# A change to a kernel

A Trainium2 kernel in raw Bass. Each change is traced through the code before it is run; then its result is given, and at the end why.

## The inputs

From the reference program:

~~~python
D_MODEL = 1024
BATCH = 1
SEQ = 256
DEPTH = 2
HEAD_DIM = 64
ROPE_THETA = 10000.0
NORM_EPS = 1e-6
D_FF = 4 * D_MODEL
Q_BLOCK = 128
A_HEADS = D_MODEL // (2 * HEAD_DIM)
IDX_HEADS = 4
DSA_TOPK = 256
B_HEADS = D_MODEL // (2 * HEAD_DIM)
B_KV_GROUPS = 2
CMP_BLOCK = 32
CMP_STRIDE = 16
CMP_HIDDEN = 256
SLC_BLOCK = 64
SLC_TOPN = 16
WINDOW = 512
C_HEADS = D_MODEL // (2 * HEAD_DIM)
EVEN_SPLITS = (A_HEADS * HEAD_DIM, HEAD_DIM, HEAD_DIM, IDX_HEADS * HEAD_DIM, HEAD_DIM, IDX_HEADS, B_HEADS * HEAD_DIM, 6 * B_KV_GROUPS * HEAD_DIM, 3 * B_HEADS)
EVEN_IN = sum(EVEN_SPLITS)
EVEN_MIX = (A_HEADS + B_HEADS) * HEAD_DIM
ODD_MIX = C_HEADS * 2 * HEAD_DIM
ODD_IN = 3 * ODD_MIX
N_MIXERS = 2
N_POOL_LAYERS = (DEPTH + 1) // 2
N_MOBA_LAYERS = DEPTH // 2
POOL_WINDOWS = (2, 4, 8, 16)
N_POOL_GROUPS = len(POOL_WINDOWS)
POOL_GROUP = D_MODEL // N_POOL_GROUPS
N_HEADS = D_MODEL // HEAD_DIM
MOBA_BLOCK = 256
MOBA_TOPK = 3
Q_CHUNK = 128
NUM_BUCKETS = 32
EPS = 1e-6
def setup_inputs(seed=0):
    out = dict(first_inputs(seed))
    for name, value in second_inputs(seed + 1).items():
        if name != "x":
            out[name + "_2"] = value
    return out
def setup_inputs(seed=0):
    import zlib
    import numpy as np
    out = dict(_drawn_inputs(seed))
    spreads = {}
    factors = {'even_cmp_pe': 8.0,
     'odd_lambda': 8.0,
     'norm_mix_2': 8.0,
     'norm_mlp_2': 4.654,
     'pool_scale_2': 4.25,
     'norm_final_2': 7.892,
     'rel_bias_2': 4.937}
    for name, (base, spread) in spreads.items():
        noise = np.random.default_rng([zlib.crc32(name.encode()), seed]).standard_normal(out[name].shape)
        drawn = base * np.exp(spread * noise) if base else spread * noise
        out[name] = jnp.asarray(drawn.astype(out[name].dtype))
    for name, factor in factors.items():
        out[name] = (out[name] * factor).astype(out[name].dtype)
    return out
~~~

## The kernel

This version passes the check below. Parts that the changes do not touch are left out, as marked.

~~~python
import concourse.bass as bass
from concourse import mybir
from contextlib import ExitStack
import math
import numpy as np
T = 256
D = 1024
KB = D // 128
NT = T // 128
HD = 64
FF = 4 * D
EPS = 1e-6
SPLIT = 2048
# ... lines 14 to 16 left out
TOPK = min(256, T // 4)
NBLK = 15
# ... lines 19 to 21 left out
V_MIX, V_MLP, V_MIX2, V_MLP2, V_POOL, V_C, V_SUB = 0, 16, 32, 48, 64, 72, 80
V_BMOD = 81
V_PE = V_BMOD + 96
C_EARLY = C_VEC + V_PE + 32
# ... lines 26 to 37 stand in the diff
NPLAIN = 8
PLAIN_CMP, PLAIN_OUT = 8, 14
NRAW = LAST + NPLAIN
# ... lines 41 to 97 left out
def build(nc, a):
# ... lines 99 to 101 left out
    with ctx:
        def sb(name, shape, dt=fp32):
            return ctx.enter_context(nc.sbuf_tensor(name, shape, dt))
        def sem(name):
            return ctx.enter_context(nc.semaphore(name))
# ... lines 107 to 111 left out
        uh = sb("uh", [128, KB, T], f32r)
        ul = sb("ul", [128, KB, T], f32r)
# ... lines 114 to 116 left out
        qk = sb("qk", [128, 16, T])
        vo = sb("vo", [128, 2, NT, D])
        P = sb("P", [128, 4, 384])
        PT = sb("PT", [128, 2, 384])
        con = sb("con", [128, C_END])
        cb = sb("cb", [128, D])
        one_t = sb("one", [128, 1])
        modr = sb("modr", [128, 96])
        mod = sb("mod", [128, 96])
        gain = sb("gain", [128, 4, KB])
        gpool = sb("gpool", [128, KB])
# ... lines 128 to 131 left out
        rstd = sb("rstd", [128, NT])
# ... lines 133 to 135 left out
        sums = sb("sums", [128, 24, 2])
# ... lines 137 to 146 left out
        bank = [ctx.enter_context(nc.psum_tensor(f"bank{i}", [128, 512], fp32)) for i in range(8)]
        gdram = nc.dram_tensor("bias_rows", [16, 128 * 512], fp32, kind="Internal").ap()
        rdram = nc.dram_tensor("feature_rows", [5, 3, D], fp32, kind="Internal").ap()
        one = one_t[:, :]
        ident = con[:, C_ID:C_ID + 128]
        swap = con[:, C_SW:C_SW + 128]
        causal_mask = con[:, C_MASK:C_MASK + 384]
        tri = con[:, C_TRI:C_TRI + 128]
        vec = con[:, C_VEC:C_VEC + V_BMOD]
        bmod = con[:, C_VEC + V_BMOD:C_VEC + V_BMOD + 96]
        cpe = con[:, C_VEC + V_PE:C_VEC + V_PE + 32]
        v_ = vo[:, 0, :, :]
        o_ = vo[:, 1, :, :]
        stage = [qk[:, 8 * j:8 * j + 8, :].rearrange("p b n -> p (b n)").rearrange("p (r n) -> p r n", r=2)
                 for j in range(2)]
        uf = u[:, :, :].rearrange("p b n -> p (b n)")
        ut = uf.rearrange("p (t n) -> p t n", t=NT)
        un = u
        def out_part(j, hi):
            if j < 2:
                return (hh if hi else hl)[:, j, :].rearrange("p (b n) -> p b n", b=2)
# ... lines 168 to 173 stand in the diff
        hact = [work[0:30, 1, 256 * kv:256 * kv + 256] for kv in range(2)]
        htmp = [work[0:30, 0, 256 * kv:256 * kv + 256] for kv in range(2)]
        relb = work[0:32, 1, 0:16]
        hot = work[0:32, 1, 128:512]
        gmask = work[0:16, 2, 0:384]
        lamw = P[:, 0, 0:256].rearrange("p (a n) -> p a n", a=4)
        lamp = P[:, 1, 0:128].rearrange("p (a n) -> p a n", a=2)
# ... lines 181 to 183 left out
        hrep = uf[:, 0:240].rearrange("p (a n) -> p a n", a=2)
        rel = [cb[:, 0:384], cb[:, 384:768], o_[:, 0, 0:384], o_[:, 1, 0:384]]
        oT = [uf[:, c0:c0 + 512].rearrange("p (b n) -> p b n", b=2) for c0 in (512, 1024, 1536, 0)]
# ... lines 187 to 193 left out
        xs_ready, turned, un_ready, ul_ready = sem("xs_ready"), sem("turned"), sem("un_ready"), sem("ul_ready")
# ... lines 195 to 200 left out
        row_out, row_in = [sem(f"row_out{k}") for k in range(5)], [sem(f"row_in{k}") for k in range(5)]
        mod_ready = sem("mod_ready")
# ... lines 203 to 214 left out
        gate_exp = sem("gate_exp")
        d_t2, d_sw, d_add, d_v = sem("d_t2"), sem("d_sw"), sem("d_add"), sem("d_v")
        v_ps, b_v = sem("v_ps"), sem("b_v")
# ... lines 218 to 224 stand in the diff
        s_tr = {ph: sem(f"s_tr_{ph}") for ph in "edb"}
        s_pt = {ph: sem(f"s_pt_{ph}") for ph in "edb"}
        s_pv = {ph: sem(f"s_pv_{ph}") for ph in "edb"}
# ... lines 228 to 231 left out
        out_ready, out_done = sem("out_ready"), sem("out_done")
        def acc_no(e):
            return 3 * (e - 1 if e < 5 else e - 2)
# ... lines 235 to 253 stand in the diff
            return 14 * l + s - 1
        LAST_OF = {1: MLP0 - 1, 2: MLP0 + 31, 3: MLP1 - 1, 4: MLP1 + 31, 6: POOL, 7: MLP2 + 31, 8: MLP3 - 1, 9: MLP3 + 31}
        EVENT_OF_MLP = (2, 4, 7, 9)
# ... lines 257 to 266 left out
        def _(sp):
            for t in range(NT):
                sp.dma_start(x[:, t, :], a["x"][128 * t:128 * t + 128, :]).then_inc(in_x[t], 16)
                if t == 0:
                    sp.dma_start(con[:, 0:C_EARLY], a["con"][:, 0:C_EARLY]).then_inc(in_con, 16)
            for n in range(NRAW):
                if n == 2:
                    sp.dma_start(con[:, C_EARLY:], a["con"][:, C_EARLY:]).then_inc(in_late, 16)
# ... lines 275 to 280 left out
                sp.dma_start(raw[:, n % RING, 0:w], a["stream"][n, :, 0:w]).then_inc(loaded[n % RING], 16)
            for t in range(NT):
                sp.wait_ge(out_ready, 2 * t + 2)
                sp.dma_start(a["out"][128 * t:128 * t + 128, :], o_[:, t, :]).then_inc(out_done, 16)
# ... lines 285 to 288 left out
        def _(pool):
            pool.dma_start(relb, a["rel_bias"]).then_inc(in_misc, 16)
            pool.dma_start(hot, a["hot"]).then_inc(in_misc, 16)
            pool.dma_start(gmask, a["gmask"]).then_inc(in_misc, 16)
# ... lines 293 to 296 left out
            def rows_to(k, n=1):
                pool.wait_ge(row_sb, k + 1)
                pool.dma_start(rdram[k, 0:n, :].rearrange("n (b p) -> b n p", p=128), rowb[:, 0:n, :]).then_inc(row_out[k], 16)
            def row_from(k, dst, n=0):
                pool.wait_ge(row_out[k], 16)
                pool.dma_start(dst, rdram[k, n, :].partition_broadcast(128)).then_inc(row_in[k], 16)
            pool.wait_ge(e_add, 1)
            pool.wait_ge(ul_ready, ul_no(1, 0))
            for c in range(4):
                src = qk[64 * (c % 2):64 * (c % 2) + 64, KC + c // 2, :]
                pool.dma_start(kc2[0:64, c, :], src).then_inc(kc2_in, 16)
                pool.dma_start(kc2[64:128, c, 0:T - 1], src[:, 1:T]).then_inc(kc2_in, 16)
            pool.wait_ge(e_add, 5)
            pool.dma_start(qk[64:128, KA, :], qk[0:64, KA, :]).then_inc(ki_in, 16)
            pool.dma_start(qk[0:64, KI, :], qk[64:128, KI, :]).then_inc(ki_in, 16)
            rows_to(0)
            pool.wait_ge(s_max["e"], 8)
            row_from(0, cb[:, :])
            pool.wait_ge(bias_sb, 1)
            for m in range(3):
# ... lines 317 to 322 left out
                                       gb[h:h + 1, :].unsqueeze(1).to_broadcast([1, 128, 384])).then_inc(bias_out, 16)
                    pool.wait_ge(used, LAST_OF[3] + 1)
                else:
# ... lines 326 to 337 stand in the diff
                        pool.wait_ge(x_ready, x_no(6, 1, 1))
                        row_from(2, gateb)
                    if g >= 2:
# ... lines 341 to 343 left out
            pool.wait_ge(ul_ready, ul_no(8, 0))
            for h in range(16):
                if h >= 8:
                    pool.wait_ge(s_max["b"], h - 7)
                pool.dma_start(hank[:, h % 8, :], bass.AP(gdram.tensor, 128 * 512 * h + 127, [[511, 128], [1, T]]))\
                    .then_inc(h_in[h % 8], 16)
                if h == 7:
                    rows_to(3)
                    row_from(3, cb[:, :])
            pool.wait_ge(used, LAST_OF[8] + 1)
            pool.dma_start(fing, a["fin_g2"].partition_broadcast(128)).then_inc(in_fin, 16)
            rows_to(4)
            row_from(4, gateb)
        @block.scalar
        def _(act):
            split = [0]
            achain = [0]
            def hi_upto(m):
                while split[0] <= min(m, LAST - 1):
                    c = split[0]
                    n = raw_index(c)
                    act.wait_ge(loaded[n % RING], loaded_value(n))
                    if c >= RING:
                        act.wait_ge(used, c - RING + 1)
                    w = width_of(c)
                    nc.scalar.activation(whi[:, c % RING, 0:w], raw[:, n % RING, 0:w], ACT.Copy).then_inc(hi_ready, 1)
                    split[0] += 1
            def deviation(e, tiles=(0, 1), halves=(0, 1)):
                for t in tiles:
                    for h in halves:
                        if e == 0:
                            act.wait_ge(in_x[t], 16)
                        else:
                            act.wait_ge(x_ready, x_no(e, t, h))
                        nc.scalar.activation(o_[:, t, 512 * h:512 * h + 512], x[:, t, 512 * h:512 * h + 512], ACT.Square,
                                             accum_out=ss[:, 2 * t + h:2 * t + h + 1]).then_inc(ss_ready, 1)
                    if h == 1:
                        act.wait_ge(ss_ready, ss_no(e, t, 1))
                        act.wait_ge(bias_ready, std_no(e, t))
                        nc.scalar.activation(std[:, t:t + 1], ss[:, 2 * t + 1:2 * t + 2], ACT.Sqrt, scale=1.0 / D,
                                             bias=bias[:, t:t + 1]).then_inc(std_ready, 1)
            def upper(e, t, g, shift=None, out=None):
                ts = slice(128 * t, 128 * t + 128)
                for b in range(KB):
                    if b % 2 == 0:
                        act.wait_ge(turned, turned_no(e, t) + b // 2 + 1)
                    c = 256 * (b % 2) + 128 * t
                    src = bank[turn_of(e)[b // 2]][:, c:c + 128]
                    dst = (un if out is None else out)[:, b, ts]
                    if shift is None:
                        nc.scalar.activation(dst, src, ACT.Copy, scale=g[:, b:b + 1]).then_inc(un_ready, 1)
                    else:
                        nc.scalar.activation(dst, src, ACT.Identity, scale=g[:, b:b + 1],
                                             bias=shift[:, b:b + 1]).then_inc(un_ready, 1)
            def mlp(l):
                m0 = MLPS[l]
                for t in range(NT):
                    hi_upto(m0 + 2 + t)
                    if t == 0:
                        act.wait_ge(tm_ps, l + 1)
                    else:
                        act.wait_ge(used, m0 + 2)
                    nc.scalar.activation(work[:, t, :], bank[t][:, :], ACT.Relu).then_inc(tm_relu, 1)
# ... lines 407 to 413 stand in the diff
                    nc.scalar.activation(hh[:, s, :], bank[2 + s][:, :], ACT.Copy).then_inc(hh_done, 1)
                hi_upto(m0 + 5)
                for s in range(2, 16):
# ... lines 417 to 420 left out
                    hi_upto(m0 + up_idx(s) + 4)
# ... lines 422 to 424 left out
                    hi_upto(m0 + dn_idx(s - 2) + 4)
            def pair_exps(ph, p):
                for c in range(2):
                    n = 2 * p + c
                    act.wait_ge(s_max[ph], n + 1)
                    for t, (c0, c1) in enumerate(((0, 128), (128, 384))):
                        ins = nc.scalar.activation(P[:, n % 4, c0:c1], P[:, n % 4, c0:c1], ACT.Exp, bias=nmax[:, n, t:t + 1],
                                                   scale=-1.0, accum_out=sums[:, n, t:t + 1])
                    ins.then_inc(s_exp[ph], 1)
            def turned_copy(ph, p, c):
# ... lines 435 to 440 left out
                nc.scalar.activation(PT[:, p % 2 if ph == "d" else c, :], bank[5][:, 0:384], ACT.Copy).then_inc(s_pt[ph], 1)
# ... lines 442 to 448 left out
            def turned_columns(k, n=1):
                act.wait_ge(row_ps, k + 1)
                if k:
                    act.wait_ge(row_out[k - 1], 16)
                nc.scalar.activation(rowb[:, 0:n, :], bank[6][0:8, 0:128 * n].rearrange("p (n f) -> p n f", n=n), ACT.Copy)\
                    .then_inc(row_sb, 1)
# ... lines 455 to 472 left out
            for t in range(NT):
# ... lines 474 to 477 left out
                nc.scalar.activation(v_[:, t, 0:VT], bank[t][:, 0:VT], ACT.Copy).then_inc(vt_ready, 1)
            act.wait_ge(vt_ready, NT)
            nc.scalar.activation(gates[:, :, :], v_[:, :, VT_GATE:VT], ACT.Exp, scale=-1.0).then_inc(gate_exp, 1)
            for i, q in E_UNITS:
                if (i, q) in E_SWAP:
# ... lines 483 to 486 left out
                    if b0 == KA:
                        nc.scalar.activation(qk[0:64, KA, :], b[0:64, 0, :], ACT.Copy)
                        nc.scalar.activation(qk[64:128, KI, :], b[64:128, 0, :], ACT.Copy).then_inc(e_add, 1)
                    else:
                        nc.scalar.activation(qk[:, b0:b0 + 2, :], b, ACT.Copy).then_inc(e_add, 1)
# ... lines 492 to 499 left out
                if (i, q) in E_TAKE:
# ... lines 501 to 505 left out
                    nc.scalar.activation(oT[c], bank[7][:, :].rearrange("p (b n) -> p b n", b=2), ACT.Copy).then_inc(e_oc, 1)
# ... lines 507 to 526 left out
            def value_copy(h, t, base, m, done):
# ... lines 528 to 531 left out
                nc.scalar.activation(v_[:, t, 512 * h:512 * h + 512], bank[t][:, :], ACT.Copy).then_inc(done, 1)
# ... lines 533 to 553 left out
            for i, q in QUARTERS:
# ... lines 555 to 558 left out
                if q == 1 and 1 <= i <= 12 and MIXER[i - 1][0] == "f":
# ... lines 560 to 562 left out
                    nc.scalar.activation(qk[:, 2 * j:2 * j + 2, :], bank[k][:, :].rearrange("p (b n) -> p b n", b=2), ACT.Copy)\
# ... lines 564 to 568 left out
                if (i, q) in VALUE_AT["d"] and VALUE_AT["d"][i, q] % 2:
                    j = VALUE_AT["d"][i, q] // 2
                    act.wait_ge(s_pv["d"], 2 * j + 2)
                    nc.scalar.activation(uf[:, 0:512], bank[7][:, :], ACT.Square).then_inc(r_sq, 1)
# ... lines 573 to 575 left out
                    pair_exps("d", SCORE_AT["d"][i, q])
                hi_beside(DIFF, i, q)
            for t in range(NT):
# ... lines 579 to 599 stand in the diff
                upper(7, t, gain[:, 2, :], mod[:, 48:56])
            hi_upto(MOBA + 3)
            for i, q in QUARTERS:
                if (i, q) in ((1, 3), (9, 3)):
                    value_copy(i // 8, 0, 2, MOBA + i, b_v)
                elif (i, q) in ((2, 0), (10, 0)):
                    value_copy(i // 8, 1, 2, MOBA + i - 1, b_v)
                    if i == 2:
                        turned_columns(3)
                if q == 0 and 1 <= i <= 12 and MIXER[i - 1][0] == "f":
# ... lines 610 to 612 left out
                    nc.scalar.activation(qk[:, 2 * j:2 * j + 2, :], b, ACT.Copy, scale=HD ** -0.5 if j < 4 else 1.0)\
# ... lines 614 to 621 left out
            act.wait_ge(mod_ready, 3)
# ... lines 623 to 628 left out
        def _(dve):
            split = [0]
            chain = [0]
            def link(ins):
                chain[0] += 1
                ins.then_inc(dchain, 1)
                dve.wait_ge(dchain, chain[0])
            def lo_upto(m):
                while split[0] <= min(m, LAST - 1):
                    c = split[0]
                    w = width_of(c)
                    dve.wait_ge(hi_ready, c + 1)
                    nc.vector.tensor_tensor(wlo[:, c % RING, 0:w], raw[:, raw_index(c) % RING, 0:w],
                                            whi[:, c % RING, 0:w].bitcast(fp32), ALU.subtract).then_inc(lo_ready, 1)
                    split[0] += 1
            def residual(e, tiles=(0, 1), halves=(0, 1), gate=None):
                for t in tiles:
                    for h in halves:
                        i = x_no(e, t, h) - x_no(e, 0, 0) if e not in (4, 5) else 2 * t + h
                        if i < 3:
                            dve.wait_ge(acc_ready, acc_no(e) + i + 1)
                        elif e == 1:
                            dve.wait_ge(plain_used, NPLAIN)
                        else:
                            dve.wait_ge(used, LAST_OF[e] + 1)
                        xs = x[:, t, 512 * h:512 * h + 512]
                        if gate is None:
                            nc.vector.tensor_tensor(xs, bank[acc_of(e)[2 * t + h]][:, :], xs, ALU.add).then_inc(x_ready, 1)
                        else:
                            link(nc.vector.tensor_tensor(work[:, i, :], bank[acc_of(e)[2 * t + h]][:, :],
                                                         gate[:, 512 * h:512 * h + 512], ALU.mult))
                            nc.vector.tensor_tensor(xs, work[:, i, :], xs, ALU.add).then_inc(x_ready, 1)
            def inverse(e, t):
                dve.wait_ge(ss_ready, ss_no(e, t, 0))
                nc.vector.tensor_scalar(bias[:, t:t + 1], ss[:, 2 * t:2 * t + 1], 1.0 / D, EPS, ALU.mult, ALU.add)\
                    .then_inc(bias_ready, 1)
                dve.wait_ge(std_ready, std_no(e, t))
                link(nc.vector.reciprocal(rstd[:, t:t + 1], std[:, t:t + 1]))
            def scaled(e, t):
                inverse(e, t)
                for q in range(4):
                    c = slice(256 * q, 256 * q + 256)
                    nc.vector.tensor_scalar(o_[:, t, c], x[:, t, c], rstd[:, t:t + 1], None, ALU.mult).then_inc(xs_ready, 1)
            def gained(e, t, out, done):
                for h in range(2):
                    c = slice(512 * h, 512 * h + 512)
                    nc.vector.scalar_tensor_tensor(out=out[:, t, c], in0=x[:, t, c], scalar=rstd[:, t:t + 1],
                                                   in1=fing[:, c], op0=ALU.mult, op1=ALU.mult).then_inc(done, 1)
            def lower(e, t):
                ts = slice(128 * t, 128 * t + 128)
                for q in range(4):
                    b = slice(2 * q, 2 * q + 2)
                    dve.wait_ge(un_ready, un_no(e, t) + 2 * q + 2)
                    link(nc.vector.tensor_copy(uh[:, b, ts], un[:, b, ts]))
                    nc.vector.tensor_tensor(ul[:, b, ts], un[:, b, ts], uh[:, b, ts].bitcast(fp32), ALU.subtract)                        .then_inc(ul_ready, 1)
            def add_and_norm(e, gate=None):
                for t in range(NT):
                    residual(e, (t,), gate=gate)
                    scaled(e, t)
                    lower(e, t)
            def mlp(l):
# ... lines 690 to 703 left out
                if l == 0:
                    dve.wait_ge(row_in[0], 16)
                for s in range(2, 16):
# ... lines 707 to 715 left out
                    nc.vector.tensor_tensor(hl[:, s % 2, :], work[:, 2 + s % 2, :], hh[:, s % 2, :].bitcast(fp32),
                                            ALU.subtract).then_inc(hl_done, 1)
                    lo_upto(m0 + dn_idx(s - 2) + 4)
            def mod_vectors(m):
                dve.wait_ge(st_done[0], 8 * (m + 1))
                dve.wait_ge(st_done[1], 8 * (m + 1))
                link(nc.vector.tensor_tensor(mod[:, 32 * m:32 * m + 32], modr[:, 32 * m:32 * m + 32],
                                             bmod[:, 32 * m:32 * m + 32], ALU.add))
                def scaled_gain(i, sc, g):
                    return nc.vector.scalar_tensor_tensor(out=gain[:, i, :], in0=mod[:, sc:sc + 8], scalar=1.0,
                                                          in1=vec[:, g:g + 8], op0=ALU.add, op1=ALU.mult)
                if m == 0:
                    scaled_gain(0, 8, V_MIX2)
                    ins = nc.vector.tensor_tensor(gpool[:, :], mod[:, 16:24], vec[:, V_POOL:V_POOL + 8], ALU.mult)
                elif m == 1:
                    scaled_gain(1, 32, V_MLP2)
                    ins = scaled_gain(2, 56, V_MIX2 + 8)
                else:
                    ins = scaled_gain(3, 80, V_MLP2 + 8)
                ins.then_inc(mod_ready, 1)
# ... lines 736 to 784 left out
            def rope_in_place(b, q, r, n=2):
                cs = con[:, (C_COSQ if q else C_COS):][:, 0:T].unsqueeze(1).to_broadcast([128, n, T])
                sn = con[:, (C_SINQ if q else C_SIN):][:, 0:T].unsqueeze(1).to_broadcast([128, n, T])
                src = b[:, 0:256 * n].rearrange("p (b n) -> p b n", b=n)
# ... lines 789 to 804 left out
            nc.vector.tensor_reduce(lam[:, 0:2], lamp[:, :, :], AX.X, ALU.add).then_inc(lam_in, 1)
# ... lines 806 to 808 left out
            nc.vector.tensor_tensor(cact[:, :], cact[:, :], vec[:, V_C:V_C + 8], ALU.mult).then_inc(col_ready, 1)
# ... lines 810 to 814 left out
            nc.vector.tensor_tensor(gb[:, :], bank[6][0:16, 0:384], gmask, ALU.add).then_inc(bias_sb, 1)
# ... lines 816 to 846 left out
            def blocks_of_keys():
                dve.wait_ge(kc2_in, 128)
                for c in range(4):
                    kv, g = c // 2, c % 2
                    src = bass.AP(kc2.tensor, kc2.offset + c * T, [list(kc2.ap[0]), [2, 16], [16, NBLK]])
# ... lines 852 to 855 left out
            def gelu_in(kv, b):
                dve.wait_ge(g_sq, kv + 1)
                link(nc.vector.tensor_scalar(htmp[kv], hact[kv], 0.044715, 1.0, ALU.mult, ALU.add))
                nc.vector.tensor_tensor(htmp[kv], b, htmp[kv], ALU.mult).then_inc(g_in, 1)
            def gelu(kv, b):
                dve.wait_ge(g_th, kv + 1)
                link(nc.vector.tensor_scalar(hact[kv], hact[kv], 1.0, 0.5, ALU.add, ALU.mult))
                nc.vector.tensor_tensor(hact[kv], b, hact[kv], ALU.mult).then_inc(h_act, 1)
# ... lines 864 to 878 left out
            def compressed_values():
                dve.wait_ge(vc_ps, 1)
                nc.vector.tensor_tensor(vbd[0:CW, :, :], bank[1][0:CW, 64:128].unsqueeze(1).to_broadcast([CW, 8, HD]),
                                        con[0:CW, C_HB:C_HB + 8].unsqueeze(2).to_broadcast([CW, 8, HD]), ALU.mult)                    .then_inc(vc_ready, 1)
# ... lines 883 to 886 left out
            def compressed_scores():
                dve.wait_ge(sc_ps, 1)
                src = bank[6][:, 128:368].rearrange("p (t h n) -> p t h n", t=NT, h=8)
# ... lines 890 to 905 left out
            def compressed_first():
                dve.wait_ge(e_oT, 1)
                dve.wait_ge(e_oc, 1)
                nc.vector.tensor_tensor(oT[0], bank[6][:, :].rearrange("p (b n) -> p b n", b=2), oT[0], ALU.add).then_inc(e_first, 1)
# ... lines 910 to 979 left out
            def sub_norm(j):
# ... lines 981 to 985 left out
                nc.vector.scalar_tensor_tensor(out=msq[:, 0, 0:4], in0=cst[:, 0, 0:4], scalar=128 * EPS, in1=msq[:, 0, 0:4],
                                               op0=ALU.mult, op1=ALU.add).then_inc(r_ms, 1)
# ... lines 988 to 1012 left out
                    pair_lower(0, OUT_AT["d"][i, q], lam[:, 6:7])
                lo_beside(DIFF, i, q)
            add_and_norm(3)
# ... lines 1016 to 1055 stand in the diff
            add_and_norm(7, gateb)
            lo_upto(MOBA + 3)
            mod_vectors(2)
# ... lines 1059 to 1066 left out
            dve.wait_ge(row_in[3], 16)
            add_and_norm(8, cb)
            lo_upto(MLP3 + 3)
            mlp(3)
            dve.wait_ge(row_in[4], 16)
# ... lines 1072 to 1077 left out
        def _(pe):
            mm = nc.tensor.matmul
# ... lines 1080 to 1100 left out
            def tokens(m, out, c0, n, o0=0, width=None, w=None):
                wh, wl = weights(m) if w is None else w
                for t in range(NT):
                    for k in range(KB):
                        ts = slice(128 * t, 128 * t + 128)
# ... lines 1106 to 1108 left out
            def half_values(m, g, t, base=None, steps=None):
                wh, wl = weights(m, 4)
                for k in range(4):
# ... lines 1112 to 1115 left out
                    ts = slice(128 * t, 128 * t + 128)
# ... lines 1117 to 1119 left out
            def add_rows(m, e, xh, xl, first, last, tiles=(0, 1), steps=None):
                wh, wl = weights(m, 2)
                for t in tiles:
                    for h in range(2):
                        if steps is not None:
                            steps(2 * t + h)
                        for k in range(2):
                            ts = slice(128 * t, 128 * t + 128)
# ... lines 1128 to 1142 left out
            def norm(e, t):
                for b in range(KB):
                    c = 256 * (b % 2) + 128 * t
                    if b % 2 == 0:
                        pe.wait_ge(xs_ready, 4 * (dg_no(e, t) - 1) + b // 2 + 1)
                        if t:
                            pe.wait_ge(un_ready, un_no(e, 0) + b + 2)
                    ins = nc.tensor.transpose(bank[turn_of(e)[b // 2]][:, c:c + 128], o_[:, t, 128 * b:128 * b + 128], ident)
                    if b % 2:
                        ins.then_inc(turned, 1)
            def turn_columns(*cols):
                for n, col in enumerate(cols):
                    ins = nc.tensor.transpose(bank[6][0:8, 128 * n:128 * n + 128], col, ident)
                ins.then_inc(row_ps, 1)
            def mlp(l, turns):
                m0 = MLPS[l]
                e = EVENT_OF_MLP[l] - 1
                def first(c, t):
# ... lines 1161 to 1163 left out
                    ts = slice(128 * t, 128 * t + 128)
                    for k in range(KB):
                        if c == 0:
                            pe.wait_ge(ul_ready, ul_no(e, t) + k // 2 + 1)
# ... lines 1168 to 1199 left out
                first(0, 0)
                norm(e, 1)
                first(1, 0)
# ... lines 1203 to 1209 stand in the diff
                elif l == 3:
                    pe.wait_ge(mod_ready, 3)
                    turn_columns(mod[:, 88:96])
# ... lines 1213 to 1264 left out
            def joined_values(r, p):
# ... lines 1266 to 1274 left out
                mm(bank[7][:, 256 + o0:384 + o0], q[:, 256:384], v_[:, 1, vs], start=False, stop=True).then_inc(s_pv["d"], 1)
# ... lines 1276 to 1335 left out
            def even_values():
                for t in range(NT):
                    for g in range(2):
# ... lines 1339 to 1341 left out
                        for k in range(4):
                            pe.wait_ge(ul_ready, ul_no(0, t) + 2 * g + k // 2 + 1)
                            ts = slice(128 * t, 128 * t + 128)
# ... lines 1345 to 1352 left out
            def even_swap(r):
# ... lines 1354 to 1356 left out
                mm(bank[k][:, 0:w], swap, work[:, 2 + r % 2, 0:w], start=False, stop=True, skip_group_check=True).then_inc(e_sw, 1)
# ... lines 1358 to 1433 left out
            def even_back(c, steps):
# ... lines 1435 to 1438 left out
                for t in range(NT):
                    for h in range(2):
# ... lines 1441 to 1443 left out
                        for k in range(2):
                            ins = mm(bank[acc_of(1)[2 * t + h]][:, :], oT[c][:, k, 128 * t:128 * t + 128],
                                     w[:, k, 512 * h:512 * h + 512], start=c == 0 and k == 0, stop=c == 3 and k == 1,
                                     skip_group_check=True)
# ... lines 1448 to 1453 left out
            for i in range(2, 14):
# ... lines 1455 to 1470 left out
                if i == E_CC:
                    pe.wait_ge(in_misc, 64)
                    mm(bank[6][0:16, 0:384], relb, hot, start=True, stop=True).then_inc(bias_T, 1)
# ... lines 1474 to 1500 left out
            def dswap(i, q):
                if q == 1 and i <= 12 and MIXER[i - 1][0] == "f":
# ... lines 1503 to 1505 left out
                    mm(bank[k][:, :], swap, work[:, 2 + r % 2, :], start=False, stop=True, skip_group_check=True)\
                        .then_inc(d_sw, 1)
            for i, (kind, j, k) in enumerate(MIXER):
# ... lines 1509 to 1517 left out
                elif kind == "f":
                    pe.wait_ge(lo_ready, DIFF + i + 1)
                    if i in (3, 4, 10):
                        pe.wait_ge(d_v, {3: 1, 4: 2, 10: 3}[i])
                    elif i > 2:
                        pe.wait_ge(d_add, {5: 1, 6: 3, 7: 4, 11: 6}[i])
# ... lines 1524 to 1542 stand in the diff
            mlp(2, True)
            for i, (kind, j, k) in enumerate(MIXER):
                if i == 0:
                    both_halves(MOBA, 7)
                    pe.wait_ge(mod_ready, 3)
                    turn_columns(mod[:, 64:72])
# ... lines 1549 to 1561 left out
def constants(vectors):
    con = np.zeros((128, C_END), np.float32)
    p = np.arange(128)
    con[p, C_ID + p] = 1
    con[p, C_SW + (p ^ 32)] = 1
    con[:, C_MASK:C_MASK + 384] = np.where(np.arange(384)[None, :] % 256 > p[:, None], np.float32(NEG), np.float32(0))
    con[:, C_MASK + 128:C_MASK + 256] = 0
    con[:, C_TRI:C_TRI + 128] = np.where(p[None, :] > p[:, None], np.float32(MARK), np.float32(0))
    inv = (1.0 / (np.float32(10000.0) ** (np.arange(0, HD, 2, dtype=np.float32) / np.float32(HD)))).astype(np.float32)
    ang = np.arange(T, dtype=np.float32)[None, :] * inv[p % 32][:, None]
    cos, sin = np.cos(ang).astype(np.float32), np.sin(ang).astype(np.float32)
# ... lines 1573 to 1582 stand in the diff
        end = 16 * np.arange(NBLK) + 31
        con[:, C_CMP + NBLK * t:C_CMP + NBLK * t + NBLK] = end[None, :] <= (128 * t + p)[:, None]
        con[:, C_CMPN + NBLK * t:C_CMPN + NBLK * t + NBLK] = np.where(end[None, :] <= (128 * t + p)[:, None], 0, np.float32(NEG))
    col = C_VEC
    for v in vectors:
        n = v.size // 128
        con[:, col:col + n] = v.reshape(n, 128).T
        col += n
    dist = 255 - np.arange(384)
    d = np.maximum(dist, 0)
    nf = np.maximum(d, 1).astype(np.float32)
    large = 16 + (np.log(nf / np.float32(16)) / np.float32(math.log(64)) * np.float32(16)).astype(np.int32)
    bucket = np.where(d < 16, d, np.minimum(large, 31))
    hot = np.zeros((32, 384), np.float32)
# ... lines 1597 to 1602 stand in the diff
        return w.transpose(1, 0, 2).reshape(128, -1)
    def rows(w, c):
        return w[256 * c:256 * c + 256].reshape(2, 128, D).transpose(1, 0, 2).reshape(128, -1)
    def values(w, h, k):
        return columns(w[512 * k:512 * k + 512], slice(2 * D + 512 * h, 2 * D + 512 * h + 512))
    def span(c0, n=256):
        return np.arange(c0, c0 + n)
    def heads(j):
        return np.concatenate([span(964 + 256 * gg + 64 * j, 64) for gg in range(2)])
    w = g["even_w_in"][0]
    vt = np.concatenate([span(1860, 128), span(2116, 128), span(576, 64), span(960, 4), span(2244, 24)])
    out = [columns(w[512 * k:512 * k + 512], vt) for k in range(2)]
    out += [columns(w, span(1476)), columns(w, np.concatenate([span(1732, 128), span(1988, 128)])),
            columns(w, np.concatenate([heads(0), heads(1)])), columns(w, span(640)),
            columns(w, np.concatenate([span(512, 64), span(896, 64)])), columns(w, np.concatenate([heads(2), heads(3)]))]
    for kv in range(2):
        for half in range(2):
            out.append(columns(g["even_cmp_w1"][0][kv][1024 * half:1024 * half + 1024], span(0)))
    out += [columns(w, span(0)), columns(w, span(256))]
    wo = g["even_w_out"][0]
    back = np.concatenate([np.concatenate([span(512 + 256 * gg + 64 * j, 64) for gg in range(2)]) for j in range(4)] + [span(0, 512)])
    out += [rows(wo[back], c) for c in range(4)]
    def mlp(up, down):
        order = [columns(up, span(256 * s)) for s in range(3)]
        for s in range(3, 16):
            order += [rows(down, s - 3), columns(up, span(256 * s))]
        return order + [rows(down, s) for s in range(13, 16)]
    def mixer(w, wo):
        return ([values(w, j, k) if kind == "v" else columns(w, span(256 * j)) for kind, j, k in MIXER] +
                [rows(wo, c) for c in range(4)])
    out += mlp(g["mlp_w_up"][0], g["mlp_w_down"][0])
    out += mixer(g["odd_w_in"][0], g["odd_w_out"][0])
    out += mlp(g["mlp_w_up"][1], g["mlp_w_down"][1])
    out.append(g["w_pool_2"][0].reshape(4, 2, 128, 256).transpose(2, 0, 1, 3).reshape(128, -1))
    out += mlp(g["w_up_2"][0], g["w_down_2"][0])
    out += mixer(g["w_qkv_2"][0], g["w_o_2"][0])
    out += mlp(g["w_up_2"][1], g["w_down_2"][1])
    stream = np.zeros((NRAW, 128, SPLIT), np.float32)
    for n, chunk in enumerate(out):
        stream[n, :, :chunk.shape[1]] = chunk
    return stream
def kernel(**inputs):
# ... lines 1645 to 1648 left out
    f32 = _mybir.dt.float32
    g = {k: _np.ascontiguousarray(_np.asarray(v)) for k, v in inputs.items()}
    con, hot, gmask = constants([g[k] for k in ("mix_norm_g", "mlp_norm_g", "norm_mix_2", "norm_mlp_2", "pool_scale_2", "c_2",
# ... lines 1652 to 1658 stand in the diff
    nc = _bacc.Bacc("TRN2", target_bir_lowering=False, num_devices=1)
    ap = {k: nc.dram_tensor(f"in_{k}", v.shape, f32, kind="ExternalInput").ap() for k, v in arrays.items()}
    ap["out"] = nc.dram_tensor("out_y", (T, D), f32, kind="ExternalOutput").ap()
    build(nc, ap)
    r = _run(nc, [{f"in_{k}": v for k, v in arrays.items()}], core_ids=[0])
    return r.results[0]["out_y"].reshape(1, T, D)
~~~

## The check

Each version is built for the chip and then run in the instruction-level simulator with its race detector on. The run must end, and the outputs must be finite and agree with the reference within bounds. A version can fail by a data race, a semaphore race, a deadlock, NaN or inf, wrong values, a read of memory that it has not written, or a refusal by the build. The simulator fills memory that was never written with NaN and refuses most reads of bytes that still belong to an earlier tile.

## Change 1, to the kernel above

~~~diff
--- before.py
+++ after.py
@@ -26,12 +26,15 @@
 C_SW = C_EARLY
 C_TRI = C_SW + 128
 C_COS, C_SIN, C_COSQ, C_SINQ = (C_TRI + 128 + 256 * i for i in range(4))
-C_CORR = C_SINQ + 256
-C_HB = C_CORR + 128
+C_HB = C_SINQ + 256
 C_CMP = C_HB + 8
 C_CMPN = C_CMP + NT * NBLK
 C_MASK = C_CMPN + NT * NBLK
 C_END = C_MASK + 384
+WIDEST = 16
+W_NEXT, W_SECOND, W_GROUP = 128, 128 + WIDEST, 256 + WIDEST
+W_SUM = 4 * W_GROUP
+W_END = W_SUM + 256
 QA, QI, KA, KI, QB, KC, VC, KS, KW = 0, 4, 6, 7, 8, 12, 13, 14, 15
 EVEN, MLP0, DIFF, MLP1, POOL, MLP2, MOBA, MLP3, LAST = 0, 10, 42, 58, 90, 91, 123, 139, 171
 MLPS = (MLP0, MLP1, MLP2, MLP3)
@@ -168,6 +171,8 @@
             return (uh if hi else ul)[:, 2 * j:2 * j + 2, :]
         gateb = vo[:, 0, 0, :]
         fing = vo[:, 0, 1, :]
+        win = P[:, :, :].rearrange("p a n -> p (a n)")
+        gain_row, shift_row = uf[:, 0:D], uf[:, D:2 * D]
         kc2 = uf[:, 0:1024].rearrange("p (c t) -> p c t", c=4)
         blk = uf[:, 1024:1984].rearrange("p (c l n) -> p c l n", c=2, l=16)
         hank = u
@@ -218,7 +223,7 @@
         d_sq, d_rv, d_rt = sem("d_sq"), sem("d_rv"), sem("d_rt")
         b_copied = sem("b_copied")
         h_in = [sem(f"h_in{i}") for i in range(8)]
-        p_h, p_sum, p_hi = sem("p_h"), sem("p_sum"), sem("p_hi")
+        p_h, p_sum, p_hi, in_win = sem("p_h"), sem("p_sum"), sem("p_hi"), sem("in_win")
         s_ps = {ph: sem(f"s_ps_{ph}") for ph in "edb"}
         s_max = {ph: sem(f"s_max_{ph}") for ph in "edb"}
         s_exp = {ph: sem(f"s_exp_{ph}") for ph in "edb"}
@@ -235,19 +240,19 @@
         def x_no(e, t, h):
             if e in (4, 5):
                 return 12 + 4 * t + 2 * (e - 4) + h + 1
-            return 4 * (e - 1) + (2 * h + t if e == 6 else 2 * t + h) + 1
+            return 4 * (e - 1) + 2 * t + h + 1
         def ss_no(e, t, h):
             if e in (4, 5):
                 return 16 + 4 * t + 2 * (e - 4) + h + 1
-            return 4 * e + (2 * h + t if e == 6 else 2 * t + h) + 1
+            return 4 * e + 2 * t + h + 1
         def std_no(e, t):
             return 8 + 2 * t + e - 3 if e in (4, 5) else 2 * e + t + 1
         def dg_no(e, t):
             return 2 * (e if e < 4 else e - 1) + t + 1
         def turned_no(e, t):
-            return 4 * (dg_no(e, t) - 1)
+            return ul_no(e, t)
         def un_no(e, t):
-            return 8 * (dg_no(e, t) - 1)
+            return 2 * ul_no(e, t)
         def ul_no(e, t):
             return 4 * (2 * (e if e < 4 else e - 2) + t)
         def relu_no(l, s):
@@ -326,12 +331,15 @@
                     pool.wait_ge(used, LAST_OF[6] + 1)
                 if m == 1:
                     pool.dma_start(fing, a["fin_g"].partition_broadcast(128)).then_inc(in_fin, 16)
+                    pool.dma_start(win[:, 0:W_END], a["windows"]).then_inc(in_win, 16)
                 for i in range(16):
                     g = 16 * m + i
                     if m == 1 and i == 2:
-                        rows_to(1)
+                        rows_to(1, 3)
                     elif m == 1 and i == 4:
                         row_from(1, gateb)
+                        for n in range(2):
+                            row_from(1, uf[:, D * n:D * n + D], n + 1)
                     elif m == 2 and i == 2:
                         rows_to(2)
                     elif m == 2 and i == 4:
@@ -407,7 +415,7 @@
                     act.wait_ge(tm_relu, NT * l + t + 1)
                     nc.scalar.activation(work[:, 2 + t, :], work[:, t, :], ACT.Square).then_inc(tm_sq, 1)
                     if t == 0 and l:
-                        turned_columns((0, 1, 2, 4)[l])
+                        turned_columns((0, 1, 2, 4)[l], 3 if l == 1 else 1)
                 hi_upto(m0 + 4)
                 for s in range(2):
                     act.wait_ge(tm_turn, 2 * l + s + 1)
@@ -579,21 +587,23 @@
                 deviation(3, (t,))
                 upper(3, t, vec[:, V_MLP + 8:])
             mlp(1)
-            for t in range(NT):
-                deviation(4, (t,))
-                deviation(5, (t,))
-            act.wait_ge(mod_ready, 1)
-            for t in range(NT):
-                upper(5, t, gain[:, 0, :], mod[:, 0:8], qk[:, 0:8, :])
-            hi_upto(POOL + 3)
-            for g in range(4):
-                act.wait_ge(p_sum, g + 1)
-                nc.scalar.activation(uh[:, 2 * g:2 * g + 2, :], u[:, 2 * g:2 * g + 2, :], ACT.Copy).then_inc(p_hi, 1)
-            deviation(6, halves=(0,))
-            deviation(6, halves=(1,))
+            def pooled_upper(t):
+                for h in range(2):
+                    act.wait_ge(p_sum, 2 * t + h + 1)
+                    nc.scalar.activation(uh[:, 4 * h:4 * h + 4, 128 * t:128 * t + 128],
+                                         bank[2 * t + h][:, :].rearrange("p (b n) -> p b n", b=4), ACT.Copy).then_inc(p_hi, 1)
+            deviation(4, (0,))
+            deviation(5, (0,))
+            deviation(4, (1,))
+            pooled_upper(0)
+            deviation(5, (1,))
+            pooled_upper(1)
+            hi_upto(POOL + 2)
             act.wait_ge(mod_ready, 2)
             for t in range(NT):
+                deviation(6, (t,))
                 upper(6, t, gain[:, 1, :], mod[:, 24:32])
+            hi_upto(POOL + 3)
             mlp(2)
             for t in range(NT):
                 deviation(7, (t,))
@@ -1016,40 +1026,30 @@
             lo_upto(MLP1 + 3)
             mlp(1)
             dve.wait_ge(in_fin, 16)
+            mod_vectors(1)
+            dve.wait_ge(row_in[1], 48)
+            def pool_input(t):
+                inverse(5, t)
+                for q in range(4):
+                    c = slice(256 * q, 256 * q + 256)
+                    nc.vector.scalar_tensor_tensor(out=o_[:, t, c], in0=x[:, t, c], scalar=rstd[:, t:t + 1], in1=gain_row[:, c],
+                                                   op0=ALU.mult, op1=ALU.mult).then_inc(xs_ready, 1)
+            def pooled_lower(t):
+                for h in range(2):
+                    dve.wait_ge(p_hi, 2 * t + h + 1)
+                    us_ = slice(4 * h, 4 * h + 4), slice(128 * t, 128 * t + 128)
+                    nc.vector.tensor_tensor(ul[:, us_[0], us_[1]], bank[2 * t + h][:, :].rearrange("p (b n) -> p b n", b=4),
+                                            uh[:, us_[0], us_[1]].bitcast(fp32), ALU.subtract).then_inc(p_h, 1)
             for t in range(NT):
                 residual(4, (t,))
                 inverse(4, t)
                 gained(4, t, x, x_ready)
-                scaled(5, t)
-            hb, sa = qk[:, 0:8, :], qk[:, 8:16, :]
-            sbb = P[:, :, :].rearrange("p a n -> p (a n)").rearrange("p (b n) -> p b n", n=T)
-            dve.wait_ge(un_ready, un_no(6, 0))
-            for g, w in enumerate((1, 2, 4, 8)):
-                n = 8 - 2 * g
-                src = (hb, sa[:, 2:8, :], sbb[:, 2:6, :], sa[:, 6:8, :])[g]
-                dst = (sa, sbb, sa[:, 4:8, :], sbb[:, 4:6, :])[g]
-                nc.vector.tensor_copy(dst[:, 0:n, 0:w], src[:, 0:n, 0:w])
-                link(nc.vector.tensor_tensor(dst[:, 0:n, w:T], src[:, 0:n, w:T], src[:, 0:n, 0:T - w], ALU.add))
-                cor = con[:, C_CORR + 32 * g:C_CORR + 32 * g + 32].rearrange("p (b n) -> p b n", b=2)
-                link(nc.vector.tensor_tensor(dst[:, 0:2, 0:16], dst[:, 0:2, 0:16], cor, ALU.mult))
-                nc.vector.scalar_tensor_tensor(out=u[:, 2 * g:2 * g + 2, :], in0=dst[:, 0:2, :],
-                                               scalar=1.0 / (2 << g), in1=hb[:, 2 * g:2 * g + 2, :],
-                                               op0=ALU.mult, op1=ALU.subtract).then_inc(p_sum, 1)
-                if g:
-                    dve.wait_ge(p_hi, g)
-                    nc.vector.tensor_tensor(ul[:, 2 * g - 2:2 * g, :], u[:, 2 * g - 2:2 * g, :],
-                                            uh[:, 2 * g - 2:2 * g, :].bitcast(fp32), ALU.subtract).then_inc(p_h, 1)
-            dve.wait_ge(p_hi, 4)
-            nc.vector.tensor_tensor(ul[:, 6:8, :], u[:, 6:8, :], uh[:, 6:8, :].bitcast(fp32), ALU.subtract).then_inc(p_h, 1)
-            lo_upto(POOL + 3)
-            mod_vectors(1)
-            dve.wait_ge(row_in[1], 16)
-            residual(6, halves=(0,), gate=gateb)
-            residual(6, halves=(1,), gate=gateb)
-            for t in range(NT):
-                scaled(6, t)
-            for t in range(NT):
-                lower(6, t)
+                if t:
+                    pooled_lower(0)
+                pool_input(t)
+            pooled_lower(1)
+            lo_upto(POOL + 2)
+            add_and_norm(6, gateb)
             lo_upto(MLP2 + 3)
             mlp(2)
             dve.wait_ge(row_in[2], 16)
@@ -1203,7 +1203,7 @@
                 first(0, 1)
                 if l == 1:
                     pe.wait_ge(mod_ready, 1)
-                    turn_columns(gpool[:, :])
+                    turn_columns(gpool[:, :], gain[:, 0, :], mod[:, 0:8])
                 elif l == 2:
                     pe.wait_ge(mod_ready, 2)
                     turn_columns(mod[:, 40:48])
@@ -1524,19 +1524,38 @@
                     features(DIFF + i, bank[k], steps=steps if i > 2 else None).then_inc(used, 1)
             project_beside(MLP1 - 4, "d", 0, 3, dswap)
             mlp(1, False)
+            pe.wait_ge(in_win, 16)
+            pe.wait_ge(row_in[1], 48)
             for t in range(NT):
-                norm(5, t)
+                for b in (0, 4, 1, 5, 2, 6, 3, 7):
+                    r = 32 * (b // 2)
+                    mm(bank[2 * t + b // 4][:, 128 * (b % 4):128 * (b % 4) + 128], shift_row[r:r + 1, 128 * b:128 * b + 128],
+                       win[r:r + 1, W_SUM + 128 * t:W_SUM + 128 * t + 128], start=b % 4 == 0, stop=False, skip_group_check=True)
+            def pooled(t, c0, n, to=None):
+                to = t if to is None else to
+                for b in range(KB):
+                    if b % 2 == 0:
+                        pe.wait_ge(xs_ready, 4 * (dg_no(5, t) - 1) + b // 2 + 1)
+                    c = W_GROUP * (b // 2) + c0
+                    ins = mm(bank[2 * to + b // 4][:, 128 * (b % 4):128 * (b % 4) + n], o_[:, t, 128 * b:128 * b + 128],
+                             win[:, c:c + n], start=False, stop=True, skip_group_check=True)
+                    if b % 4 == 3 and to == t:
+                        ins.then_inc(p_sum, 1)
+            pooled(0, 0, 128)
+            pooled(0, W_NEXT, WIDEST, 1)
             pe.wait_ge(lo_ready, POOL + 1)
             wp = [w[:, POOL % RING, :].rearrange("p (g k n) -> p g k n", g=4, k=2) for w in (whi, wlo)]
-            for g in range(4):
-                pe.wait_ge(p_h, g + 1)
-                for t in range(NT):
-                    ts = slice(128 * t, 128 * t + 128)
+            for t in range(NT):
+                ts = slice(128 * t, 128 * t + 128)
+                if t:
+                    pooled(1, W_SECOND, 128)
+                for g in range(4):
+                    pe.wait_ge(p_h, 2 * t + g // 2 + 1)
                     for k in range(2):
                         ins = three(bank[4 + 2 * t + g // 2][:, 256 * (g % 2):256 * (g % 2) + 256], False,
                                     wp[0][:, g, k, :], wp[1][:, g, k, :], uh[:, 2 * g + k, ts], ul[:, 2 * g + k, ts],
                                     g % 2 == 0 and k == 0, g % 2 == 1 and k == 1)
-                    if g == 1 or (g == 3 and t == 0):
+                    if g % 2 and (t, g) != (1, 3):
                         ins.then_inc(acc_ready, 1)
             ins.then_inc(used, 1)
             norm(6, 0)
@@ -1573,10 +1592,6 @@
     sin = np.where((p % 64 < 32)[:, None], sin, -sin)
     con[:, C_COS:C_COS + T], con[:, C_SIN:C_SIN + T] = cos, sin
     con[:, C_COSQ:C_COSQ + T], con[:, C_SINQ:C_SINQ + T] = cos * np.float32(0.125), sin * np.float32(0.125)
-    for b in range(KB):
-        w = 2 << (b // 2)
-        t = np.arange(16)
-        con[:, C_CORR + 16 * b:C_CORR + 16 * b + 16] = (w / np.minimum(t + 1, w)).astype(np.float32)
     for h in range(8):
         con[NBLK * h:NBLK * h + NBLK, C_HB + h] = 1
     for t in range(NT):
@@ -1597,6 +1612,19 @@
     hot[bucket, np.arange(384)] = dist >= 0
     gmask = np.broadcast_to(np.where(dist >= 0, np.float32(0), np.float32(NEG)), (16, 384))
     return con, hot, np.ascontiguousarray(gmask)
+def pool_windows():
+    win = np.zeros((128, W_END), np.float32)
+    s, t = np.arange(T)[:, None], np.arange(T)[None, :]
+    for g in range(4):
+        w = 2 << g
+        weight = np.where((t >= s) & (t - s < w), np.float32(1) / np.minimum(t + 1, w).astype(np.float32), np.float32(0))
+        weight = weight - np.eye(T, dtype=np.float32)
+        c = W_GROUP * g
+        win[:, c:c + 128] = weight[:128, :128]
+        win[:, c + W_NEXT:c + W_SECOND] = weight[:128, 128:128 + WIDEST]
+        win[:, c + W_SECOND:c + W_GROUP] = weight[128:, 128:]
+        win[32 * g, W_SUM:W_END] = weight.astype(np.float64).sum(0)
+    return win
 def stream_of(g):
     def columns(w, cols):
         w = w.reshape(-1, 128, w.shape[1])[:, :, cols]
@@ -1652,7 +1680,7 @@
                                                 "odd_subln_g", "b_mod_2", "even_cmp_pe")])
     w_mod = g["w_mod_2"].transpose(0, 2, 1).reshape(48, 2, 128, D).transpose(0, 2, 1, 3)
     arrays = {
-        "x": g["x"].reshape(T, D), "con": con, "hot": hot, "gmask": gmask, "stream": stream_of(g),
+        "x": g["x"].reshape(T, D), "con": con, "windows": pool_windows(), "hot": hot, "gmask": gmask, "stream": stream_of(g),
         "cmp_w2": g["even_cmp_w2"][0], "lam": g["odd_lambda"][0], "fin_g": g["final_norm_g"], "fin_g2": g["norm_final_2"],
         "rel_bias": g["rel_bias_2"], "w_mod": _np.ascontiguousarray(w_mod),
     }
~~~

### Trace

1. Hunks in order.
- Constants: `C_CORR` goes, `C_HB` moves down; `WIDEST = 16`, `W_GROUP` = 272, `W_SUM` = 1088, `W_END` = 1344.
- Names: `win` over `P`; `gain_row`, `shift_row` over `uf`.
- Semaphore `in_win` is added.
- Numbering: `x_no` and `ss_no` for event 6; `turned_no` and `un_no` follow `ul_no`.
- Pool queue: a load of `win`; `rows_to(1, 3)`; three `row_from` on `row_in[1]`.
- ACT: three columns turned in MLP 1; `pooled_upper` from banks 0 to 3; event 6 tile by tile.
- DVE: `mod_vectors(1)` early, `pool_input`, `pooled_lower`, `add_and_norm(6, gateb)`.
- PE: three transposes in bank 6; K=1 shift products, window products in banks 0 to 3, pool products in 4 to 7.
- Host: corrections removed, `pool_windows` and the `windows` input added.

2. Shapes. `P` is 4·384 = 1536 columns and `win` takes 1344. `uf` has 8·256 = 2048 columns, exactly two rows of 1024. `W_NEXT` covers 128..143 and `W_SECOND` 144..271, which fills the 272 of one group. The widest window is 16, so token 128+j reaches tile 0 only for j ≤ 14; sixteen carry columns suffice.

3. Can the `win` load hit live attention data? The Pool queue passes `pool.wait_ge(used, LAST_OF[3] + 1)`, value 58, after every DIFF output product. PE matmuls complete in order, so its reads of `P` are over, and the exponentials preceded them. MOBA refills `P` only after MLP 2. Closed by that wait.

4. Is `u` free when the rows land there? `upper(3)` writes it and `lower(3)` reads it. `row_from` waits `row_out[1]`, which follows `row_sb`, `row_ps` and `turn_columns`. PE issues that after `first(0, 1)`, whose `ul_ready` waits cover tile 1 of event 3. The DVE reads are therefore ordered before the DMA.

5. Row contents. The transposes give [8,128] at bank 6 columns 0, 128, 256; `rearrange("n (b p) -> b n p")` puts them in feature order. Row 0 is `gpool`, row 1 the gain, row 2 the shift, matching `n + 1`. Three DMAs share `row_in[1]`, and both printed waits ask for the full 48, so partial completions cannot satisfy them. The shape of `rowb` is left out, while `rdram` holds three rows.

6. `mod_vectors(1)` now comes before the pool. It waits for 16 on each `st_done`. The old version overwrote the staging area `qk` right after `mlp(1)` with only `mod_ready` 1 waited on, so staging had to end within MLP 1. It writes gain rows 1 and 2 and mod 32..63; the transposed columns are gain 0 and mod 0..7. No overlap.

7. Counters. Events 0 to 3 leave `turned` 32, `un_ready` 64, `xs_ready` 32. Event 5 now raises only `xs_ready`, to 40. Event 6 expects `turned_no` = 4·8 = 32, `un_no` = 64 and `xs_ready` from 4·(11-1) = 40. All agree. `x_no(6,1,1)` = 24 both before and after, so the Pool queue's wait stands.

8. Does the interleave of tiles deadlock? ACT runs dev4(0), dev5(0), dev4(1), `pooled_upper(0)`, dev5(1), `pooled_upper(1)`. DVE supplies x_ready 13..16, then residual and gained for tile 1 (17..20), and only then waits `p_hi` 1 and 2. PE needs `xs_ready` 33..36 for `pooled(0, ...)` and raises `p_sum` to 1 and 2. ACT then releases DVE, which makes `inverse(5, 1)`. `ss_no` 17..24 and `std_no` 9..12 follow the same order. No cycle.

9. PSUM values. For each tile, b=0 and b=4 start banks 2t and 2t+1; the other blocks find clear bits and overwrite. Window products have `start=False` and add. The carry into tile 1 falls on bits set by its shift product. The weight's column sum is about zero, and `shift_row` times it is the algebraic shift term. `three` then reads `uh`, `ul` halves with `p_h` = 2t+g//2+1, matching `4 * h:4 * h + 4`.

10. Readers of banks 0 to 3. ACT takes bank 0 after `p_sum` 1 while PE writes bank 1. DVE reads bank 0 after `p_hi` 1 while ACT reads bank 1. The tile-0 reads also meet PE in banks 2 and 3. Separate banks throughout.

11. Do the K=1 products collide with each other? Rows 0, 32, 64, 96 are different row tiles. The Trainium skill's PSUM page says different row tiles must not write one bank × quadrant at once. Bank 2t gets rows 0, 0, 32, 32; the order 0,4,1,5,2,6,3,7 puts one product of the other bank between. The TensorE page has such tiles start about 4 ns apart, so one intervening product need not separate b=1 from b=2 on silicon. On the check: both are on one in-order queue, and completion is in program order. Whether the detector models row-tile overlap is not printed. This remains a risk. The start partitions themselves are legal.

12. Writes to 4..7 by the pool products need the residual of event 4 finished. PE waits `p_h` 1, and DVE reaches that after `residual(4, (1,))`. `acc_ready` rises at (0,1), (0,3), (1,1): three, in the 2t+h order `residual` expects.

13. `o_` reuse: deviation(6, t) waits for `x_ready` of its tile, which follows `acc_ready` or `used`, after `pooled` read that tile. `uh` tile 0 is rewritten by `lower(6, 0)` only after `norm(6, 0)`, behind all pool products. `upper(6)` overwrites `uf` after the same transposes.

14. Old code finished all four residuals of event 6 before any `scaled(6, t)`. Now `norm(6, 0)` runs before `residual(6, (1,))` reads banks 6 and 7. Is `turn_of(6)` clear of them? Its definition is left out, as is `acc_of`. Other events use `add_and_norm` in this order, but that does not fix the banks of event 6. If it named 6 or 7, sums not yet read would be overwritten; no printed line shows that.

15. Splits. By `dn_idx(13)` = 29, `mlp(1)` already splits to chunk 58+33 = 91, so `lo_ready` 91 is met before PE needs the pool weights. `POOL + 2` = 92 covers `first(1, 0)` of MLP 2, and later chunks follow. No new stall.

16. Weighing. Counts, values and buffer lifetimes agree in the printed lines. The riskiest new access is the DMA of gain and shift rows into `uf`, closed by `ul_ready` inside `first(0, 1)`. Two open risks: unseen `turn_of(6)` against the second tile's residual, and row-tile writes into one bank, a race. The forecast is that the version passes.

Verdict before the run: it passes the check (chance of passing: 66 in 100).

### Result

The version failed with a data race.

~~~text
PsumBankConflict: PSUM bank conflict (core 0): PE WRITE(bank0) and the earlier PE WRITE(bank0) both use PSUM bank 0, partitions 0-31, and nothing orders them: the earlier instruction is PE instruction #3750 and engine PE is only synchronized with PE instructions through #3699. PSUM collision: two Tensor Engine matmuls from different row tiles (stationary operands at SBUF partitions 0 and 32, tiling mode 32x128) write the same PSUM bank quadrant (partitions 0-127 and 0-127) without ordering. The PE array runs different row tiles of one tiling mode concurrently; on trn2 this is NRT error 1004 (PSUM_COLLISION) at 4 or more fp32 columns per matmul and silently wrong sums at 1-2 columns.
Prior Instruction I-8647 :  PE Matmult out=[dt.float32@bank0_set+128:[[512, 128], [1, 128]]] in=[dt.float32@P_set+1088:[[1536, 1], [1, 128]], dt.float32@u_set+1152:[[2048, 1], [1, 128]]] start_tensor_calc=False stop_tensor_calc=False tile_size=(32, 128) tile_position=(0, 0) 
Current Instruction I-8649 :  PE Matmult out=[dt.float32@bank0_set+256:[[512, 128], [1, 128]]] in=[dt.float32@P_set+50240:[[1536, 1], [1, 128]], dt.float32@u_set+66816:[[2048, 1], [1, 128]]] start_tensor_calc=False stop_tensor_calc=False tile_size=(32, 128) tile_position=(32, 0) 
~~~

## Trying a fix

Step 11 named this fault. The prior write is b=1 at `bank0+128` from row 0, the current one b=2 at `bank0+256` from row 32; only b=5 in bank 1 stands between. Each bank needs one row tile, so the packed sums must go by bank.

~~~diff
--- before.py
+++ after.py
@@ -1529,7 +1529,8 @@
             for t in range(NT):
                 for b in (0, 4, 1, 5, 2, 6, 3, 7):
-                    r = 32 * (b // 2)
+                    r = 32 * (2 * t + b // 4)
+                    c = W_SUM + 128 * (b // 2 % 2)
                     mm(bank[2 * t + b // 4][:, 128 * (b % 4):128 * (b % 4) + 128], shift_row[r:r + 1, 128 * b:128 * b + 128],
-                       win[r:r + 1, W_SUM + 128 * t:W_SUM + 128 * t + 128], start=b % 4 == 0, stop=False, skip_group_check=True)
+                       win[r:r + 1, c:c + 128], start=b % 4 == 0, stop=False, skip_group_check=True)
             def pooled(t, c0, n, to=None):
                 to = t if to is None else to
@@ -1624,5 +1625,8 @@
         win[:, c + W_NEXT:c + W_SECOND] = weight[:128, 128:128 + WIDEST]
         win[:, c + W_SECOND:c + W_GROUP] = weight[128:, 128:]
-        win[32 * g, W_SUM:W_END] = weight.astype(np.float64).sum(0)
+        total = weight.astype(np.float64).sum(0)
+        c = W_SUM + 128 * (g % 2)
+        for n in range(NT):
+            win[32 * (2 * n + g // 2), c:c + 128] = total[128 * n:128 * n + 128]
     return win
 def stream_of(g):
~~~

Banks 0, 1, 2 and 3 take their shift products only from rows 0, 32, 64 and 96. Two groups of 128 sums fill the same 256 columns, so `W_END` stays 1344, and the host packing matches the PE index. No wait is added. What the stop may have hidden is the move to 128-row products in the same banks, and the unseen `turn_of(6)` against the second tile's residual. Passing is the likelier outcome. Chance of passing: 76 in 100.

The patched version passed the check.

The pass confirms that giving each of banks 0 to 3 a single row tile removes the conflict, though the patched version was not run on a chip. The patch cures the fault without a wait and gives up no part of the change. The two kernel edits and the host packing depend on each other and were tested only together. No other printed place needs the same mending.

## Why change 1 failed

The rule is in the message and in the Trainium skill's PSUM page: different row tiles may not write one bank × quadrant at once. The page measured error 1004 at 4 or more fp32 columns; here there are 128. The hazard is therefore one of the chip, not only of the simulator. Before the change this stage had no K=1 products; `norm(5, t)` transposed `o_[:, t, ...]` over all 128 partitions, so it had one row tile.

The trace in hindsight. Step 11 named the exact pair, cited the rule and noted that one product between them need not separate them. It then set against this that PE is one in-order queue with completion in program order, and that the detector's model is not printed. Step 16 kept it as an open risk but forecast a pass.

Completion order does not answer a rule about simultaneous writes. The TensorE page starts such tiles about 4 ns apart, while 128 columns at one per cycle take about 53 ns at 2.4 GHz, so overlap is to be expected even with one product between. The `for b in (0, 4, 1, 5, 2, 6, 3, 7)` loop has no `pe.wait_ge` in it: the missing ordering is in the code itself, whatever the timing of a run. Step 16's riskiest access, the DMA into `uf`, was not it.

Step 14's suspicion, `turn_of(6)` against `residual(6, (1,))`, concerns `add_and_norm(6, gateb)`, which the repair leaves alone. The patched version has the same order and no race was reported there.

To carry over. When small-K matmuls take operands from different 32-partition starts, list the PSUM bank and quadrants each writes: two different row tiles of one tiling mode on one bank × quadrant need an ordering between them, such as a semaphore wait, since in-order issue and completion on TensorE do not keep their writes apart. Giving each bank a single row tile removes the need.
